# A change to a kernel

A Trainium2 kernel in Tile. Each change is traced through the code before it is run; then its result is given, and at the end why.

## The inputs

From the reference program:

~~~python
D_MODEL = 1024
BATCH = 1
SEQ = 1024
DEPTH = 1
DEC_BATCH = 8
DEC_SEQ = 4
PAST_LEN = 1024
PAGE_SIZE = 128
CHUNK = 128
A_GROUPS = 4
A_GROUP_DIM = 128
A_WIDTH = A_GROUPS * A_GROUP_DIM
HEAD_DIM = 64
KV_HEADS = 4
DIL_PAIRS = ((128, 1), (512, 4), (2048, 16))
N_DIL = len(DIL_PAIRS)
Q_HEADS = N_DIL * KV_HEADS
Q_W = Q_HEADS * HEAD_DIM
KV_W = KV_HEADS * HEAD_DIM
BAND = 128
MAX_WINDOW = 2048
C_WIDTH = 512
CONV_W = 3
D_FF = -(-(8 * D_MODEL) // (3 * 256)) * 256
EPS = 1e-6
SPLIT_SIZES = (A_WIDTH, A_WIDTH, Q_W, KV_W, KV_W, C_WIDTH, C_WIDTH, C_WIDTH, D_MODEL, D_MODEL, D_MODEL)
SPLIT_IDX = tuple(sum(SPLIT_SIZES[:i + 1]) for i in range(len(SPLIT_SIZES) - 1))
IN_W = sum(SPLIT_SIZES)
kernel_name = 'hybrid_gated_gmlp_dilated_conv_decoder_step'
_drawn_inputs = setup_inputs
def setup_inputs(seed: int = 0) -> dict:
    key = jax.random.key(seed)
    ks = jax.random.split(key, 24)
    f32 = jnp.float32
    def nrm(i, shape, scale):
        return jax.random.normal(ks[i], shape, f32) * scale
    win = min(MAX_WINDOW, PAST_LEN)
    return {
        'x_prompt': nrm(0, (BATCH, SEQ, D_MODEL), 1.0),
        'x_sample': nrm(1, (DEC_BATCH, DEC_SEQ, D_MODEL), 1.0),
        'cache_k_win': nrm(2, (DEPTH, DEC_BATCH, win, KV_HEADS, HEAD_DIM), 1.0),
        'cache_v_win': nrm(3, (DEPTH, DEC_BATCH, win, KV_HEADS, HEAD_DIM), 1.0),
        'state_conv': nrm(4, (DEPTH, DEC_BATCH, CONV_W - 1, C_WIDTH), 1.0),
        'g_pre_mix': 1.0 + nrm(5, (DEPTH, D_MODEL), 0.02),
        'g_post_mix': 1.0 + nrm(6, (DEPTH, D_MODEL), 0.02),
        'g_pre_ffn': 1.0 + nrm(7, (DEPTH, D_MODEL), 0.02),
        'g_post_ffn': 1.0 + nrm(8, (DEPTH, D_MODEL), 0.02),
        'w_in': nrm(9, (DEPTH, D_MODEL, IN_W), D_MODEL ** -0.5),
        'a_ln_g': 1.0 + nrm(10, (DEPTH, A_WIDTH), 0.02),
        'a_ln_b': nrm(11, (DEPTH, A_WIDTH), 0.02),
        'a_ws': nrm(12, (DEPTH, A_GROUPS, CHUNK, CHUNK), CHUNK ** -0.5),
        'a_bs': 1.0 + nrm(13, (DEPTH, A_GROUPS, CHUNK), 0.02),
        'c_conv_w': nrm(14, (DEPTH, CONV_W, C_WIDTH), CONV_W ** -0.5),
        'c_conv_b': nrm(15, (DEPTH, C_WIDTH), 0.02),
        'w_br_a': nrm(16, (DEPTH, A_WIDTH, D_MODEL), A_WIDTH ** -0.5),
        'w_br_b': nrm(17, (DEPTH, KV_W, D_MODEL), KV_W ** -0.5),
        'w_br_c': nrm(18, (DEPTH, C_WIDTH, D_MODEL), C_WIDTH ** -0.5),
        'b_gate': nrm(19, (DEPTH, 3 * D_MODEL), 0.02),
        'w_o': nrm(20, (DEPTH, D_MODEL, D_MODEL), D_MODEL ** -0.5),
        'w_ff_gate': nrm(21, (DEPTH, D_MODEL, D_FF), D_MODEL ** -0.5),
        'w_ff_up': nrm(22, (DEPTH, D_MODEL, D_FF), D_MODEL ** -0.5),
        'w_ff_down': nrm(23, (DEPTH, D_FF, D_MODEL), D_FF ** -0.5),
    }
def setup_inputs(seed=0):
    import zlib
    import numpy as np
    out = dict(_drawn_inputs(seed))
    spreads = {}
    factors = {'g_post_mix': 3.324,
     'g_pre_ffn': 3.443,
     'g_post_ffn': 56.138,
     'a_ln_g': 19.941,
     'a_ln_b': 20.26,
     'a_bs': 6.192,
     'c_conv_b': 4.378,
     'b_gate': 8.0}
    for name, (base, spread) in spreads.items():
        noise = np.random.default_rng([zlib.crc32(name.encode()), seed]).standard_normal(out[name].shape)
        drawn = base * np.exp(spread * noise) if base else spread * noise
        out[name] = jnp.asarray(drawn.astype(out[name].dtype))
    for name, factor in factors.items():
        out[name] = (out[name] * factor).astype(out[name].dtype)
    return out
~~~

## The kernel

This version passes the check below. Parts that the changes do not touch are left out, as marked.

~~~python
from contextlib import ExitStack, nullcontext
from itertools import chain
import concourse.bass as bass
import concourse.tile as tile
from concourse import mybir
from concourse._compat import with_exitstack
F32 = mybir.dt.float32
F32R = mybir.dt.float32r
AF = mybir.ActivationFunctionType
ALU = mybir.AluOpType
AX = mybir.AxisListType
P = 128
D = 1024
KD = D // P
TP = 1024
TS = 32
T = TP + TS
NB = 3
BW = T // NB
# ... lines 20 to 25 stand in the diff
FF = 2816
NF = FF // P
DIL = (1, 4, 16)
EPS = 1e-6
NEG = -1.0e30
REFETCH = 4
NKS = 672
SLOPES = [[2.0 ** (-8.0 * (g * NKV + h + 1) / 12.0) * DIL[g] for h in range(NKV)] for g in range(3)]
U_K, U_UA, U_Q, U_C, U_G = 0, 2, 6, 12, 24
U_BA, U_BC, U_BB = 48, 52, 56
U_O, U_FF = 58, 66
N_UNITS = U_FF + 3 * NF
def _unit_order():
    n = [(u, False) for u in range(U_G)]
    n[U_UA + 1] = (U_UA + 1, True)
    for br, u0 in enumerate((U_BA, U_BC)):
        for j in range(KD):
            n.append((U_G + br * 8 + j, False))
            if j % 2 == 0:
# ... lines 45 to 66 stand in the diff
        serial[0] += 1
# ... lines 68 to 73 stand in the diff
        if tag is None:
# ... lines 75 to 80 stand in the diff
            fill(t, src)
        return t
# ... lines 83 to 89 stand in the diff
    def split(x, hi, lo, eng=None):
        nc.scalar.copy(hi, x)
        (eng or nc.vector).tensor_tensor(out=lo, in0=x, in1=hi.bitcast(F32), op=ALU.subtract)
    def mm3(out, w, x, start, stop):
        nc.tensor.matmul(out, w[0], x[0], start=start, stop=False)
        nc.tensor.matmul(out, w[0], x[1], start=False, stop=False)
        nc.tensor.matmul(out, w[1], x[0], start=False, stop=stop)
    order = _unit_order()
    ready, fetched, pace = [], [0], [None]
    def load(n):
        raw = wp.tile([P, 1024], F32, tag="wr", name=nm("wr"), bufs=3)
        pace[0] = nc.sync.dma_start(out=raw, in_=i["w"][n])
        return raw
    def fill(out, in_):
        with tc.issue_after(pace[0].ins):
            nc.sync.dma_start(out=out, in_=in_)
# ... lines 106 to 112 stand in the diff
        split(raw, hi, lo, nc.gpsimd if U_O <= n < U_O + KD and not spare else None)
        return hi, lo
    def ahead(n):
        while len(ready) < n and fetched[0] < len(order):
            m, spare = order[fetched[0]]
            ready.append((m, fetch(m, spare)))
            fetched[0] += 1
    def unit(n, more=1):
        ahead(1 + more)
        m, halves = ready.pop(0)
        assert m == n, (m, n)
        return halves
    def bs(b):
        return slice(b * BW, (b + 1) * BW)
    ones = const("ones", [P, P])
    nc.vector.memset(ones, 1.0)
# ... lines 129 to 138 stand in the diff
        t = tmp("tb")[:, :w]
# ... lines 140 to 152 stand in the diff
            out = small([P, LW], "rstd", 1)[:, :w]
        nc.vector.transpose(out, t)
        return out
    vecs = const("vecs", [P, 72])
    nc.sync.dma_start(out=vecs, in_=i["vecs"])
    G_PM, G_QM, G_PF, G_QF, V_BG, V_CW, V_CB = 0, 8, 16, 24, 32, 56, 68
    def vec(off):
        return vecs[:, off : off + 1]
    h_hi = [U(F32R) for _ in range(KD)]
    h_lo = [U(F32R) for _ in range(KD)]
    def load_blk(src, parts=1, ts=None):
        ts = ts or [U() for _ in range(3)]
        for q in range(3):
            n = min(3, KD - 3 * q)
            step = n if parts == 1 else 1
            for c in range(0, n, step):
                nc.sync.dma_start(
                    out=ts[q][:, c * BW : (c + step) * BW], in_=src[:, 3 * q + c : 3 * q + c + step, :]
                )
        return ts
    def blk(ts, k):
        return ts[k // 3][:, (k % 3) * BW : (k % 3 + 1) * BW]
    def first_sums(xt):
        sums = []
        for q in range(2):
            ssum = small([P, LW], "ssum", 3)[:, :BW]
            for k in range(4 * q, 4 * q + 4):
                sq = ssum if k % 4 == 0 else tmp()[:, :BW]
                nc.scalar.activation(sq, blk(xt, k), AF.Square)
                if k % 4:
                    nc.vector.tensor_add(ssum, ssum, sq)
            sums.append(ssum)
        return sums
    def proj(w, b, ps):
        for k in range(KD):
            c = slice(k * P, (k + 1) * P)
            mm3(
                ps[:, :BW],
                (w[0][:, c], w[1][:, c]),
                (h_hi[k][:, bs(b)], h_lo[k][:, bs(b)]),
                k == 0,
                k == KD - 1,
# ... lines 195 to 203 stand in the diff
            return f(*args)
    def scale_in(b, xt, k0, k1):
        for k in range(k0, k1):
            x, hi, lo = blk(xt, k), h_hi[k][:, bs(b)], h_lo[k][:, bs(b)]
            with tc.issue_after(after[0]):
                last = nc.scalar.activation(hi, x, AF.Copy, scale=vec(G_PM + k))
            after[0] = last.ins
            nc.vector.scalar_tensor_tensor(
                out=lo, in0=x, scalar=vec(G_PM + k), in1=hi.bitcast(F32), op0=ALU.mult, op1=ALU.subtract
            )
    def rows_norm(b, xt):
        rstd(*then(first_sums, xt), out=rb[:, bs(b)], soon=False)
    xts = [[U() for _ in range(3)] for _ in range(NB)]
    claim(*xts[1], *xts[2])
    raw = [wp.tile([P, 1024], F32, tag="wr", name=nm("wr"), bufs=3)]
    for k in range(KD):
        if k % 4 == 0:
            cs = slice(k * P, (k + 4) * P)
            nc.sync.dma_start(out=raw[0][:, cs], in_=i["w"][U_K][:, cs])
        nc.sync.dma_start(out=blk(xts[0], k), in_=i["xT"][0][:, k, :])
    raw += [load(U_K + 1), load(U_UA)]
    w4 = [[wp.tile([P, 1024], F32R, tag=t, name=nm(t), bufs=3) for t in ("wh", "wl")]]
    for k in range(0, KD, 4):
        cs = slice(k * P, (k + 4) * P)
        then(split, raw[0][:, cs], w4[0][0][:, cs], w4[0][1][:, cs])
        scale_in(0, xts[0], k, k + 4)
    for q, (m, spare) in enumerate(order[1:4]):
        w4.append(then(fetch, m, spare, raw[q + 1] if q < 2 else None))
    fetched[0] = 4
    for b in (1, 2):
        load_blk(i["xT"][b], KD, xts[b])
    for b in range(NB):
# ... lines 236 to 243 left out
        for f in range(4):
            dst = (kT[f] if f < 2 else uT[f - 2])[:, bs(b)]
# ... lines 246 to 251 left out
    def wv_half(c):
        wv = []
        for k2 in range(KD // 2):
            raw = wp.tile([P, 1024], F32, tag="wr", name=nm("wr"), bufs=3)
            nc.sync.dma_start(out=raw[:, : 2 * HV], in_=i["wv"][c, k2])
            hi, lo = U(F32R), U(F32R)
# ... lines 258 to 261 left out
    hs = wp.tile([P, 1024], F32R, tag="wh", name=nm("wh"), bufs=3)
# ... lines 263 to 284 left out
    ps = psum("t")
# ... lines 286 to 384 left out
        for half in range(2):
# ... lines 386 to 395 left out
        ps = psum("s")
# ... lines 397 to 408 left out
    def regroup(dst, ps, g, b):
        d, n0, n = DIL[g], b * BW, PB[b]
# ... lines 411 to 439 left out
    for g in range(3):
# ... lines 441 to 468 left out
        for hp in range(2):
# ... lines 470 to 473 left out
            bias = U()[:, :512].rearrange("p (h k) -> p h k", h=2)
            fill(bias, i["bias"][f].rearrange("p (h k) -> p h k", h=2))
            ot = U(F32, TP)
            claim(ot)
            oT[g][hp] = ot
            po, late = [None], []
            def values(n, nk, pT):
                if n % 4 == 0:
                    po[0] = psum("o")
                for c in range(nk):
                    kb = n - nk + 1 + c
                    for h in range(2):
                        hd = (hp * 2 + h) * 64
                        at = (h * nk + c) * P
                        nc.tensor.matmul(
# ... lines 489 to 492 left out
                            stop=c == nk - 1,
                        )
                if n % 4 == 3:
                    nc.scalar.copy(ot[:, (n // 4) * 512 : (n // 4 + 1) * 512], po[0])
            for n in range(8):
                two = n > 0 if g == 0 else (n % 2 == 1 if g == 1 else False)
                nk = 2 if two else 1
                c0 = 0 if (two or g == 2) else P
# ... lines 501 to 507 stand in the diff
                    ps = pss[h][:, (n % 2) * 256 : (n % 2) * 256 + nk * P]
                    nc.tensor.matmul(
                        ps,
                        qT[hs_, n * P : (n + 1) * P],
                        kg[hp][hs_, k0 : k0 + nk * P],
# ... lines 513 to 515 left out
                    nc.vector.tensor_tensor_reduce(
                        out=pt[:, h, : nk * P],
                        in0=ps,
                        in1=bias[:, h, c0 : c0 + nk * P],
                        scale=1.0,
                        scalar=-3.0e38,
                        op0=ALU.add,
# ... lines 523 to 525 left out
                nc.vector.tensor_scalar(
                    out=nmax, in0=stg[:, n, hp * 2 : hp * 2 + 2], scalar1=-1.0, scalar2=None, op0=ALU.mult
                )
                for h in range(2):
                    sc = pt[:, h, : nk * P]
                    nc.scalar.activation(
# ... lines 532 to 534 left out
                        bias=nmax[:, h : h + 1],
                        accum_out=stg[:, n, 4 + hp * 2 + h : 5 + hp * 2 + h],
                    )
                tp = psum("t")
                for h in range(2):
                    for c in range(nk):
                        at = (h * nk + c) * P
                        last = nc.tensor.transpose(tp[:, at : at + P], pt[:, h, c * P : (c + 1) * P], ident)
                pT = tmp("tb")
                nc.vector.tensor_copy(pT[:, : 2 * nk * P], tp[:, : 2 * nk * P])
                late.append((n, nk, pT))
                if n % 2 and n > 1:
                    with tc.issue_after(last.ins):
                        for _ in range(2):
# ... lines 549 to 557 left out
                nc.scalar.dma_start(out=sd[k], in_=sv[:, :, k, :])
        else:
            sd = st_dram[:, 2, :].rearrange("(p i r) e -> r p i e", i=8, r=2)
            for r in range(2):
# ... lines 562 to 568 stand in the diff
        hp, bg = se // 2, se % 2
        msk = U()
        fill(msk[:, :NKS], i["maskS"][se])
        kv = [U() for _ in range(5)]
# ... lines 573 to 576 left out
        for _ in range(3):
            yield
        pa, pb = psum("s"), psum("s")
        for j in range(4):
            b = bg * 4 + j
            qb = qs[:, hp, b, :]
            r = slice(32 * j, 32 * j + 32)
# ... lines 584 to 587 left out
        m0 = small([P, 1], "m0")
        m = stS[:, 0, se : se + 1]
        nc.vector.tensor_tensor_reduce(
            out=s[:, :512], in0=pa, in1=msk[:, :512], scale=1.0, scalar=-3.0e38,
            op0=ALU.add, op1=ALU.max, accum_out=m0,
        )
        nc.vector.tensor_tensor_reduce(
            out=s[:, 512:NKS], in0=pb[:, :160], in1=msk[:, 512:NKS], scale=1.0, scalar=m0,
            op0=ALU.add, op1=ALU.max, accum_out=m,
        )
        nm_ = small([P, 1], "nms")
        nc.vector.tensor_scalar(out=nm_, in0=m, scalar1=-1.0, scalar2=None, op0=ALU.mult)
        nc.scalar.activation(
            s[:, :NKS], s[:, :NKS], AF.Exp, bias=nm_, accum_out=stS[:, 1, se : se + 1]
        )
        yield
        pT = U()
        tp = psum("t")
# ... lines 606 to 608 left out
        tp = psum("t")
# ... lines 610 to 613 left out
        yield
        po = psum("o")
        for j in range(4):
            r = slice(32 * j, 32 * j + 32)
# ... lines 618 to 623 left out
                )
            nc.tensor.matmul(
                po[r, :P], pT[:TS, 640 + 32 * j : 640 + 32 * j + 32], v_smp[:, hp * P : (hp + 1) * P],
                start=False, stop=True,
            )
        nc.scalar.copy(oS[:, se, :], po[:, :P])
        yield
    def branch_in(o0, nk):
        xs = []
        for k in range(nk):
            t = U()
            fill(t, outs[o0 + k])
            hi, lo = U(F32R), U(F32R)
            split(t, hi, lo)
            xs.append((hi, lo))
        return xs
    def mix_groups():
        sel_raw = U()[:12, : 6 * P]
# ... lines 642 to 646 left out
        yield
        mg = [stn[:, :, g, 0:4] for g in range(3)]
# ... lines 649 to 652 left out
        nc.vector.tensor_tensor(out=mx, in0=mg[0], in1=mg[1], op=ALU.max)
        nc.vector.tensor_tensor(out=mx, in0=mx, in1=mg[2], op=ALU.max)
        for g in range(3):
            nc.vector.tensor_tensor(out=rw[:, :, g * 4 : g * 4 + 4], in0=mg[g], in1=mx, op=ALU.subtract)
        nc.scalar.activation(rw, rw, AF.Exp)
        for g in range(3):
            dst = den if g == 0 else dtmp
            nc.vector.tensor_tensor(out=dst, in0=rw[:, :, g * 4 : g * 4 + 4], in1=dn[g], op=ALU.mult)
            if g:
                nc.vector.tensor_add(den, den, dtmp)
        nc.vector.reciprocal(den, den)
        for g in range(3):
            s = rw[:, :, g * 4 : g * 4 + 4]
            nc.vector.tensor_tensor(out=s, in0=s, in1=den, op=ALU.mult)
        yield
        yield
        rT = U(F32R, TP)[:12], U(F32R, TP)[:12]
        for half in range(2):
            tp = psum("t")
            for n in range(4):
                nc.tensor.transpose(tp[:12, n * P : (n + 1) * P], rw[:, half * 4 + n, :], ident)
            cols = slice(half * 512, (half + 1) * 512)
            split(tp[:12], rT[0][:, cols], rT[1][:, cols])
        yield
        ob = [U(), U()]
        for hp in range(2):
            for g in range(3):
                for half in range(2):
                    ps = psum("s")
                    for q in range(2):
                        nc.tensor.matmul(
                            ps,
                            sel12[:, (g * 2 + hp) * P : (g * 2 + hp + 1) * P],
                            rT[q][:, half * 512 : (half + 1) * 512],
# ... lines 687 to 690 left out
                    n0 = half * 512 // d
                    src = oT[g][hp].rearrange("p (c a) -> p a c", c=d)[:, n0 : n0 + 512 // d, :]
                    psv = ps.rearrange("p (a c) -> p a c", c=d)
                    dst = ob[hp][:, half * 512 : (half + 1) * 512]
# ... lines 695 to 701 stand in the diff
                        nc.vector.tensor_add(dst, dst, t5)
                yield
            nc.scalar.dma_start(out=outs[4 + hp][:, :TP], in_=ob[hp][:, :TP])
    def sample_sum():
        tp = psum("t")
        nc.tensor.transpose(tp[:4, :P], stS[:, 0, :], ident)
        nc.tensor.transpose(tp[:4, P : 2 * P], stS[:, 1, :], ident)
        sT = tmp()[:4, : 2 * P]
# ... lines 710 to 712 left out
        yield
        mxs = small([4, 4, 8], "mxs", 1)
        nc.vector.tensor_tensor(out=mxs, in0=mv4[:, :, 0, :], in1=mv4[:, :, 1, :], op=ALU.max)
        nc.vector.tensor_tensor(out=mxs, in0=mxs, in1=mv4[:, :, 2, :], op=ALU.max)
        ws = tmp()[:4, :P]
        nc.vector.memset(ws, 0.0)
        wv4 = ws.rearrange("p (j g x) -> p j g x", j=4, x=8)
        for g in range(3):
            nc.vector.tensor_tensor(out=wv4[:, :, g, :], in0=mv4[:, :, g, :], in1=mxs, op=ALU.subtract)
        nc.scalar.activation(ws, ws, AF.Exp)
        dsum = small([4, 4, 8], "dsum", 1)
        dt2 = small([4, 4, 8], "dt2", 1)
        for g in range(3):
            dst = dsum if g == 0 else dt2
            nc.vector.tensor_tensor(out=dst, in0=wv4[:, :, g, :], in1=dv4[:, :, g, :], op=ALU.mult)
            if g:
                nc.vector.tensor_add(dsum, dsum, dt2)
        nc.vector.reciprocal(dsum, dsum)
        for g in range(3):
            nc.vector.tensor_tensor(out=wv4[:, :, g, :], in0=wv4[:, :, g, :], in1=dsum, op=ALU.mult)
        yield
        tp = psum("t")
        nc.tensor.transpose(tp[:, :4], ws, ident[:4, :4])
        rS = small([P, 4], "rS", 1)
        nc.vector.tensor_copy(rS, tp[:, :4])
        for hp in range(2):
            yield
            ps = psum("t")
            for bg in range(2):
                se = hp * 2 + bg
                nc.vector.scalar_tensor_tensor(
                    out=oS[:, se, :], in0=oS[:, se, :], scalar=rS[:, se : se + 1], in1=hmask, op0=ALU.mult, op1=ALU.mult
                )
                nc.tensor.matmul(ps[:, bg * 16 : bg * 16 + 16], oS[:, se, :], selS, start=True, stop=True)
            obs = small([P, TS], "obs")
            nc.scalar.copy(obs, ps[:, :TS])
# ... lines 749 to 751 left out
    def conv(f, z, yb):
        nc.vector.tensor_mul(z, z, rb)
        zs = small([P, 8, 6], "zs")
        nc.vector.tensor_copy(zs[:, :, 0:2], cst[:, f])
        nc.vector.tensor_copy(zs[:, :, 2:6], z[:, TP:].rearrange("p (b t) -> p b t", t=4))
# ... lines 757 to 763 stand in the diff
            out=y[:, :TP], in0=z[:, :TP], scalar1=cw[2], scalar2=cb_, op0=ALU.mult, op1=ALU.add
        )
        ys = y[:, TP:].rearrange("p (b t) -> p b t", t=4)
        nc.vector.tensor_scalar(
            out=ys, in0=zs[:, :, 2:6], scalar1=cw[2], scalar2=cb_, op0=ALU.mult, op1=ALU.add
        )
        for s in (1, 2):
            nc.vector.scalar_tensor_tensor(
                out=y[:, s:TP], in0=z[:, : TP - s], scalar=cw[2 - s], in1=y[:, s:TP], op0=ALU.mult, op1=ALU.add
            )
            nc.vector.scalar_tensor_tensor(
                out=ys, in0=zs[:, :, 2 - s : 6 - s], scalar=cw[2 - s], in1=ys, op0=ALU.mult, op1=ALU.add
            )
            yield
# ... lines 778 to 781 left out
        yield
    attn = chain(mix_groups(), *(sample_set(se) for se in range(4)), sample_sum())
    taps = iter(())
    def tick():
        next(taps, None)
        next(attn, None)
    for f in range(4):
        z, yb = U(), U()
        for q, dst in enumerate((z, yb)):
            w = unit(U_C + 3 * f + q)
            for b in range(NB):
                ps = psum("mm")
                proj(w, b, ps)
                scaled(dst[:, bs(b)], ps, b)
                tick()
        if f == 3:
            xs_a = branch_in(0, 4)
        w = unit(U_C + 3 * f + 2)
        for b in range(NB):
            ps = psum("mm")
            proj(w, b, ps)
# ... lines 803 to 809 stand in the diff
        s = sig[:, bs(b)]
# ... lines 811 to 833 stand in the diff
        xs = branch_in(o0, 4) if br else xs_a
        for j in range(KD):
# ... lines 836 to 1013 stand in the diff
            a, x = acc[f][:, ts], x1[f][:, ts]
            nc.vector.scalar_tensor_tensor(
                out=a, in0=a, scalar=vec(G_QF + f), in1=r, op0=ALU.mult, op1=ALU.mult
            )
            (nc.vector if b == NB - 1 and f % 3 else nc.gpsimd).tensor_add(x, x, a)
            nc.sync.dma_start(out=o["yT"][:, f, ts], in_=x)
    sums = []
    for b, ts in enumerate(LB):
        w = ts.stop - ts.start
        before, sums = sums, [small([P, LW], "ssum", 3)[:, :w]]
        for f in range(KD):
            ps = ff_down(prev, ws, f, ts)
            a = acc[f][:, ts]
            last = nc.vector.tensor_tensor(out=a, in0=ps, in1=a, op=ALU.add)
            sq = tmp()[:, :w] if f else sums[0]
            nc.scalar.activation(sq, a, AF.Square)
            if f > 5 and b == NB - 1:
                sums.append(sq)
# ... lines 1032 to 1043 stand in the diff
    "v": (T, 256),
    "conv": (P, 4, 18),
    "av": (TS, AW),
}
def _shape_constants(np):
# ... lines 1049 to 1052 left out
    bias = np.full((6, P, 2, 2 * P), NEG)
    for g in range(3):
        for hp in range(2):
            for h in range(2):
                sl = SLOPES[g][hp * 2 + h]
                if g < 2:
                    bias[g * 2 + hp, :, h] = np.where((dist >= 0) & (dist <= P), -sl * dist, NEG)
                else:
                    bias[g * 2 + hp, :, h, :P] = np.where((q // 64 == k2 // 64) & (q >= k2), sl * (k2 - q), NEG)
# ... lines 1062 to 1103 left out
def _lay_out(np, a):
# ... lines 1105 to 1122 left out
    for f in range(NF):
        units += [cols(a["w_ff_gate"][0], f * P), cols(a["w_ff_up"][0], f * P)]
        units.append(a["w_ff_down"][0][f * P : (f + 1) * P])
    def fvec(v):
        return v.reshape(-1, P).T
    vecs = [fvec(a[n][0]) for n in ("g_pre_mix", "g_post_mix", "g_pre_ffn", "g_post_ffn")]
    bg = fvec(a["b_gate"][0])
    vecs.append(bg)
    vecs.append(a["c_conv_w"][0].reshape(3, 4, P).transpose(2, 1, 0).reshape(P, 12))
    vecs.append(fvec(a["c_conv_b"][0]))
    ws = a["a_ws"][0].transpose(2, 0, 1)
    ws_s = np.zeros((8, 4, 4, 8, 4), ws.dtype)
    for b in range(8):
        ws_s[b, :, :, b, :] = ws[:4, :, :4]
    pos = cache_positions()
    kc = a["cache_k_win"][0][:, pos].reshape(2, 4, 5, P, 2, P).transpose(4, 0, 5, 1, 2, 3)
    vc = a["cache_v_win"][0][:, pos].reshape(2, 4, 5, P, 2, P).transpose(4, 0, 3, 1, 2, 5)
    kv = [kc[:, :, :, :, :4], kc[:, :, :, :, 4], vc]
# ... lines 1141 to 1146 stand in the diff
        "vecs": np.concatenate(vecs, 1),
        "ln": np.stack([a["a_ln_g"][0], a["a_ln_b"][0], a["a_bs"][0].reshape(AW)]),
        "wsT": ws.reshape(P, AW),
        "wsS": ws_s.reshape(TS, 4 * TS),
        "cst": a["state_conv"][0].reshape(8, 2, 4, P).transpose(3, 2, 0, 1),
        "kv": kv.reshape(2, 2, P, 5, 1024).transpose(0, 1, 3, 2, 4),
    }
def kernel(**inputs):
# ... lines 1155 to 1170 left out
    y = r["out_yT"].transpose(2, 1, 0).reshape(T, D)
    k = r["out_kT"].T
    v = r["out_v"]
    conv = r["out_conv"].transpose(2, 1, 0).reshape(18, 512)
# ... lines 1175 to 1186 left out
~~~

## The check

Each version is built for the chip and then run in the instruction-level simulator with its race detector on. The run must end, and the outputs must be finite and agree with the reference within bounds. A version can fail by a data race, a semaphore race, a deadlock, NaN or inf, wrong values, a read of memory that it has not written, or a refusal by the build. The simulator fills memory that was never written with NaN and refuses most reads of bytes that still belong to an earlier tile. Tile gives a tile its slot at its first write; tiles of one tag take their slots in the order in which the code first writes them, while other ready work may be reordered; a deadlock over slots is found when the kernel is built.

## Change 1, to the kernel above

~~~diff
--- before.py
+++ after.py
@@ -20,6 +20,8 @@
 PB = (BW, BW, TP - 2 * BW)
 LB = (slice(0, 384), slice(384, 768), slice(768, T))
 LW = 384
+QW = T // 4
+QP = 288
 H = 64
 NKV = 4
 AW = 512
@@ -45,22 +47,19 @@
                 n.append((u0 + j // 2, False))
     n += [(u, False) for u in (U_G + 16, U_BB, *range(U_G + 17, U_G + 21), U_BB + 1, *range(U_G + 21, U_G + 24))]
     n += [(U_O + f, f >= REFETCH) for f in range(KD)]
-    n += [(U_O + f, False) for f in range(REFETCH)] * (NB - 1)
-    for f in range(0, NF, 2):
-        n += [(U_FF + 3 * (f + q // 2) + q % 2, f == 0 and q == 3) for q in range(4)]
-        if 0 < f < NF - 2:
-            n += [(U_FF + 3 * (f - 2 + q) + 2, False) for q in range(2)]
-    n += [(U_FF + 3 * f + 2, True) for f in range(NF - 4, NF)]
+    n += [(U_O + f, False) for f in range(REFETCH)] * 3
     return n
 @with_exitstack
 def tile_decoder_step(ctx: ExitStack, tc: tile.TileContext, i, o):
     nc = tc.nc
     SB, PS = bass.MemoryType.SB, bass.MemoryType.PSUM
     cp = ctx.enter_context(tc.tile_pool(name="cp", bufs=1))
-    up = ctx.enter_context(tc.tile_pool(name="up", bufs=35))
+    up = ctx.enter_context(tc.tile_pool(name="up", bufs=32))
     wp = ctx.enter_context(tc.tile_pool(name="wp", bufs=3))
     sp = ctx.enter_context(tc.tile_pool(name="sp", bufs=2))
-    pp = ctx.enter_context(tc.tile_pool(name="pp", bufs=2, space=PS))
+    front = ExitStack()
+    vp = front.enter_context(tc.tile_pool(name="vp", bufs=3))
+    pp = front.enter_context(tc.tile_pool(name="pp", bufs=2, space=PS))
     dp = ctx.enter_context(tc.tile_pool(name="dp", bufs=1, space=bass.MemoryType.DRAM))
     serial = [0]
     def nm(s):
@@ -68,6 +67,8 @@
         return f"{s}_{serial[0]}"
     def U(dt=F32, w=T):
         return up.tile([P, w], dt, tag="U", name=nm("U"))
+    def V(dt=F32):
+        return vp.tile([P, T], dt, tag="V", name=nm("V"))
     banks = {"mm": 2, "s": 4, "t": 1, "o": 1}
     turn = [0]
     def psum(tag=None):
@@ -75,6 +76,8 @@
             turn[0] += 1
             tag = ("mm", "s", "s")[turn[0] % 3]
         return pp.tile([P, 512], F32, tag=tag, name=nm(tag), bufs=banks[tag])
+    def norm_bank():
+        return psum("t")
     def const(name, shape, src=None, dt=F32):
         t = cp.tile(shape, dt, tag=name, name=name)
         if src is not None:
@@ -83,7 +86,7 @@
     def small(shape, tag, bufs=2, dt=F32):
         return sp.tile(shape, dt, tag=tag, name=nm(tag), bufs=bufs)
     def tmp(tag="ta"):
-        return small([P, 512], tag, 3)
+        return small([P, 2 * QW], tag, 3)
     def claim(*tiles):
         for t in tiles:
             nc.gpsimd.memset(t[:, :1].bitcast(F32), 0.0)
@@ -106,7 +109,8 @@
     def fetch(n, spare=False, raw=None):
         raw = raw or load(n)
         if spare:
-            hi, lo = U(F32R)[:, :1024], U(F32R)[:, :1024]
+            kept = U_O <= n < U_O + REFETCH + 2
+            hi, lo = (V(F32R) if kept else U(F32R))[:, :1024], (V(F32R) if n == U_O + REFETCH else U(F32R))[:, :1024]
         else:
             hi = wp.tile([P, 1024], F32R, tag="wh", name=nm("wh"), bufs=3)
             lo = wp.tile([P, 1024], F32R, tag="wl", name=nm("wl"), bufs=3)
@@ -129,10 +133,10 @@
     eps_t = const("eps_t", [P, 1])
     nc.vector.memset(eps_t, EPS)
     last = nc.scalar.activation(small([P, 12], "r4")[:, :4], ones[:, :4], AF.Square)
-    def rstd(*sums, out=None, soon=True, eps=None):
+    def rstd(*sums, out=None, soon=True):
         w = sums[0].shape[-1]
         n = w // 32
-        ps = psum("t")
+        ps = norm_bank()
         with tc.high_priority() if soon else nullcontext():
             for q, s in enumerate(sums):
                 nc.tensor.matmul(ps[:, :w], ones, s, start=q == 0, stop=q == len(sums) - 1)
@@ -140,13 +144,7 @@
         nc.vector.transpose(t, ps[:, :w])
         r = small([P, 12], "r4")[:, :n]
         tv = t.rearrange("p (c q) -> p c q", q=32)
-        if eps is None:
-            nc.scalar.activation(r, tv[:, :, 0], AF.Sqrt, bias=eps_t, scale=1.0 / D)
-        else:
-            nc.vector.scalar_tensor_tensor(
-                out=r, in0=tv[:, :, 0], scalar=1.0 / D, in1=eps, op0=ALU.mult, op1=ALU.add
-            )
-            nc.scalar.activation(r, r, AF.Sqrt)
+        nc.scalar.activation(r, tv[:, :, 0], AF.Sqrt, bias=eps_t, scale=1.0 / D)
         nc.vector.reciprocal(r, r)
         nc.vector.tensor_copy(tv, r.unsqueeze(2).to_broadcast([P, n, 32]))
         if out is None:
@@ -195,9 +193,9 @@
             )
     def scaled(out, ps, b):
         nc.vector.tensor_tensor(out=out, in0=ps[:, :BW], in1=rb[:, bs(b)], op=ALU.mult)
-    kT = [U(), U()]
+    kT = [V(), V()]
     uT = [U(), U()]
-    rb = U()
+    rb = V()
     after = [last.ins]
     def then(f, *args):
         with tc.issue_after(after[0]):
@@ -501,7 +499,7 @@
                 k0 = (n - nk + 1) * P
                 if n % 2 == 0:
                     pss = [psum("s"), psum("s")]
-                pt = tmp().rearrange("p (h k) -> p h k", h=2)
+                pt = tmp()[:, :512].rearrange("p (h k) -> p h k", h=2)
                 nmax = small([P, 2], "nmax", 4)
                 for h in range(2):
                     hs_ = slice(h * 64, (h + 1) * 64)
@@ -562,7 +560,7 @@
                 nc.scalar.dma_start(out=sd[r], in_=stg[r * 64 : (r + 1) * 64])
     selS = const("selS", [P, 16], i["selS"])
     stS = const("stS", [P, 2, 4])
-    oSt = U()
+    oSt = V()
     hmask = oSt[:, 512:640]
     oS = oSt[:, :512].rearrange("p (s e) -> p s e", s=4)
     def sample_set(se):
@@ -695,7 +693,7 @@
                     if g == 0:
                         nc.vector.tensor_tensor(out=dst, in0=ps, in1=oT[0][hp][:, half * 512 : (half + 1) * 512], op=ALU.mult)
                     else:
-                        t5 = tmp("tb")
+                        t5 = tmp("tb")[:, :512]
                         nc.vector.tensor_tensor(
                             out=t5.rearrange("p (a c) -> p a c", c=d), in0=psv, in1=src, op=ALU.mult
                         )
@@ -757,7 +755,7 @@
         nc.vector.tensor_copy(convo[:, f, 0:2], z[:, TP - 2 : TP])
         nc.vector.tensor_copy(convo[:, f, 2:18].rearrange("p (b t) -> p b t", t=2), zs[:, :, 4:6])
         yield
-        y = U()
+        y = V()
         cw = [vec(V_CW + 3 * f + t) for t in range(3)]
         cb_ = vec(V_CB + f)
         nc.vector.tensor_scalar(
@@ -803,7 +801,7 @@
             nc.vector.tensor_tensor(out=z[:, bs(b)], in0=ps[:, :BW], in1=z[:, bs(b)], op=ALU.mult)
             tick()
         taps = conv(f, z, yb)
-    mg_t = [[] for _ in range(NB)]
+    mg = []
     def gate_block(w, sig, v, b):
         ps = psum()
         proj(w, b, ps)
@@ -811,23 +809,22 @@
         scaled(s, ps, b)
         nc.scalar.activation(s, s, AF.Sigmoid, bias=vec(V_BG + v))
     def gate(u, v):
-        sig, w = U(), unit(u)
+        sig, w = V(), unit(u)
         for b in range(NB):
             gate_block(w, sig, v, b)
             tick()
         return sig
-    def merge(j, b, sig, w, xs, first=False):
-        ps = psum()
+    def merge(j, ts, sig, w, xs, first=False):
+        ps = psum()[:, : ts.stop - ts.start]
         nk = len(xs)
         for k in range(nk):
             c = ((j % (KD // nk)) * nk + k) * P
             mm3(
-                ps[:, :BW], (w[0][:, c : c + P], w[1][:, c : c + P]), (xs[k][0][:, bs(b)], xs[k][1][:, bs(b)]),
+                ps, (w[0][:, c : c + P], w[1][:, c : c + P]), (xs[k][0][:, ts], xs[k][1][:, ts]),
                 k == 0, k == nk - 1,
             )
-        dst = blk(mg_t[b], j)
-        s = sig[:, bs(b)]
-        nc.vector.tensor_tensor(out=dst if first else s, in0=ps[:, :BW], in1=s, op=ALU.mult)
+        dst, s = mg[j][:, ts], sig[:, ts]
+        nc.vector.tensor_tensor(out=dst if first else s, in0=ps, in1=s, op=ALU.mult)
         if not first:
             nc.vector.tensor_add(dst, dst, s)
     for br, (o0, u0, v0) in enumerate(((0, U_BA, 0), (6, U_BC, 16))):
@@ -836,178 +833,263 @@
             sig = gate(U_G + br * 8 + j, v0 + j)
             if j % 2 == 0:
                 wbr = unit(u0 + j // 2)
+            if br == 0:
+                mg.append(U())
             for b in range(NB):
-                if br == 0 and j % 3 == 0:
-                    mg_t[b].append(U())
-                merge(j, b, sig, wbr, xs, br == 0)
+                merge(j, bs(b), sig, wbr, xs, br == 0)
     xs = branch_in(4, 2)
-    for j in range(KD - 1):
+    for j in range(KD):
         sig = gate(U_G + 16 + j, 8 + j)
         if j % 4 == 0:
             wbr = unit(U_BB + j // 4)
-        for b in range(NB):
-            merge(j, b, sig, wbr, xs)
-    sig, w = U(), unit(U_G + 23)
+        if j < KD - 1:
+            for b in range(NB):
+                merge(j, bs(b), sig, wbr, xs)
+    def qs_(q):
+        return slice(q * QW, (q + 1) * QW)
+    def qblk(ts, k):
+        return ts[k // 4][:, (k % 4) * QW : (k % 4 + 1) * QW]
     mx_hi, mx_lo = [], []
-    for b in range(NB):
-        gate_block(w, sig, 15, b)
-        merge(KD - 1, b, sig, wbr, xs)
-        mx_hi.append([])
-        mx_lo.append([])
+    for q in range(4):
+        merge(KD - 1, qs_(q), sig, wbr, xs)
+        mx_hi.append([U(F32R), U(F32R)])
+        mx_lo.append([U(F32R), U(F32R)])
         for j in range(KD):
-            if j % 3 == 0:
-                mx_hi[b].append(U(F32R))
-                mx_lo[b].append(U(F32R))
-            split(blk(mg_t[b], j), blk(mx_hi[b], j), blk(mx_lo[b], j))
+            split(mg[j][:, qs_(q)], qblk(mx_hi[q], j), qblk(mx_lo[q], j))
     x1_dram = dp.tile([P, KD, T], F32, tag="x1_dram", name="x1_dram")
-    h2 = []
-    mixes = [None] * NB
-    held, sums2 = [], [None] * NB
-    def wo_mm(b, f0, f1):
+    mixes, held = [None] * 4, []
+    def wo_mm(q, f0, f1):
         if f0 == 0:
-            mixes[b] = [U(), U(), U()], small([P, LW], "ssum", 3)[:, :BW]
-            if b == 0:
-                claim(*mixes[b][0])
-        mix, ssum = mixes[b]
+            mixes[q] = [U(), U()], [U(), U()], small([P, LW], "ssum", 3)[:, :QP]
+            first = qblk(mixes[q - 1][0] if q else mx_hi[0], 0)[:, :1].bitcast(F32)
+            for t in (*mixes[q][0], *mixes[q][1]):
+                nc.gpsimd.tensor_copy(t[:, :1], first)
+            for c in range(2):
+                nc.sync.dma_start(out=mixes[q][1][c], in_=i["xQ"][q, c])
+        mix, _, ssum = mixes[q]
         for f in range(f0, f1):
-            if b == 0 or f < REFETCH:
+            if q == 0 or f < REFETCH:
                 w = unit(U_O + f)
                 if f >= REFETCH:
                     held.append(w)
             else:
                 w = held[f - REFETCH]
-            ps = psum()
+            ps = psum()[:, :QW]
             for k in range(KD):
                 c = slice(k * P, (k + 1) * P)
-                mm3(ps[:, :BW], (w[0][:, c], w[1][:, c]), (blk(mx_hi[b], k), blk(mx_lo[b], k)), k == 0, k == KD - 1)
-            nc.scalar.copy(blk(mix, f), ps[:, :BW])
-            sq = ssum if f == 0 else tmp()[:, :BW]
-            nc.scalar.activation(sq, ps[:, :BW], AF.Square)
-            if f:
-                nc.vector.tensor_add(ssum, ssum, sq)
-    def norm_in(b):
-        xts[b] = load_blk(i["xT"][b])
-        h2.append(([U(F32R) for _ in range(3)], [U(F32R) for _ in range(3)]))
-        claim(*h2[b][0], *h2[b][1])
-    rf = U()
-    def wo_norm(b):
-        mix, ssum = mixes[b]
-        r = rstd(ssum)
-        sums2[b] = small([P, LW], "ssum", 3)[:, :BW]
+                mm3(ps, (w[0][:, c], w[1][:, c]), (qblk(mx_hi[q], k), qblk(mx_lo[q], k)), k == 0, k == KD - 1)
+            nc.scalar.copy(qblk(mix, f), ps)
+            sq = ssum[:, :QW] if f == 0 else tmp()[:, :QW]
+            nc.scalar.activation(sq, ps, AF.Square)
+            if f == 0:
+                nc.scalar.activation(ssum[:, QW:], ps[:, : QP - QW], AF.Square)
+            else:
+                nc.vector.tensor_add(ssum[:, :QW], ssum[:, :QW], sq)
+    def wo_norm(q):
+        mix, x, ssum = mixes[q]
+        r = rstd(ssum)[:, :QW]
+        s2 = small([P, LW], "ssum", 3)[:, :QP]
         for f in range(KD):
-            t, hi, lo = blk(mix, f), blk(h2[b][0], f), blk(h2[b][1], f)
+            t = qblk(mix, f)
             nc.vector.scalar_tensor_tensor(
                 out=t, in0=t, scalar=vec(G_QM + f), in1=r, op0=ALU.mult, op1=ALU.mult
             )
-            nc.vector.tensor_add(t, t, blk(xts[b], f))
-            nc.scalar.activation(hi, t, AF.Copy, scale=vec(G_PF + f))
-            nc.vector.scalar_tensor_tensor(
-                out=lo, in0=t, scalar=vec(G_PF + f), in1=hi.bitcast(F32), op0=ALU.mult, op1=ALU.subtract
-            )
-            sq = tmp("tb")[:, :BW] if f else sums2[b]
+            nc.vector.tensor_add(t, t, qblk(x, f))
+            sq = tmp("tb")[:, :QW] if f else s2[:, :QW]
             nc.scalar.activation(sq, t, AF.Square)
-            if f:
-                nc.vector.tensor_add(sums2[b], sums2[b], sq)
+            if f == 0:
+                nc.scalar.activation(s2[:, QW:], t[:, : QP - QW], AF.Square)
+            else:
+                nc.vector.tensor_add(s2[:, :QW], s2[:, :QW], sq)
             if f % 2:
                 yield
-        for q in range(3):
-            n = min(3, KD - 3 * q)
+        for c in range(2):
             nc.scalar.dma_start(
-                out=x1_dram[:, 3 * q : 3 * q + n, bs(b)],
-                in_=mix[q][:, : n * BW].rearrange("p (f t) -> p f t", f=n),
+                out=x1_dram[:, 4 * c : 4 * c + 4, qs_(q)], in_=mix[c].rearrange("p (f t) -> p f t", f=4)
             )
-    def ff_norm(b):
-        rstd(sums2[b], out=rf[:, bs(b)], soon=False)
-    for b in range(NB):
-        if b:
-            norm_in(b - 1)
-            wo_mm(b, 0, 1)
-            part = wo_norm(b - 1)
-            for f in range(1, 6):
-                next(part, None)
-                wo_mm(b, f, f + 1)
-            wo_mm(b, 6, KD)
-            ff_norm(b - 1)
-        else:
-            wo_mm(b, 0, KD)
-    norm_in(2)
-    acc = [None] * KD
-    def ff_in(w, b):
-        ps = psum()
-        for k in range(KD):
-            c = slice(k * P, (k + 1) * P)
-            mm3(ps[:, :BW], (w[0][:, c], w[1][:, c]), (blk(h2[b][0], k), blk(h2[b][1], k)), k == 0, k == KD - 1)
-        return ps
-    def ff_gate(w, b):
-        ps = ff_in(w, b)
-        s = tmp()[:, :BW]
-        nc.vector.tensor_tensor(out=s, in0=ps[:, :BW], in1=rf[:, bs(b)], op=ALU.mult)
-        nc.scalar.activation(s, s, AF.Silu)
-        return s
-    def ff_mul(w, b, s, a):
-        ps = ff_in(w, b)
-        nc.vector.tensor_tensor(out=s, in0=ps[:, :BW], in1=s, op=ALU.mult)
-        split(s, a[0][:, bs(b)], a[1][:, bs(b)])
-    def ff_up(f):
-        wg, wu = unit(U_FF + 3 * f), unit(U_FF + 3 * f + 1)
-        a = U(F32R), U(F32R)
-        for b in range(NB):
-            ff_mul(wu, b, ff_gate(wg, b), a)
-        return a
-    def ff_up_first():
-        a = [(U(F32R), U(F32R)) for _ in range(2)]
-        w = [unit(U_FF), unit(U_FF + 1), unit(U_FF + 3), unit(U_FF + 4, 0)]
-        part = wo_norm(2)
-        for q in range(2):
-            for b in range(2):
-                ff_mul(w[2 * q + 1], b, ff_gate(w[2 * q], b), a[q])
-                next(part, None)
-        next(part, None)
-        ff_norm(2)
-        for q in range(2):
-            ff_mul(w[2 * q + 1], 2, ff_gate(w[2 * q], 2), a[q])
-        return a
+        r = rstd(s2)[:, :QW]
+        for f in range(KD):
+            nc.vector.scalar_tensor_tensor(
+                out=qblk(x, f), in0=qblk(mix, f), scalar=vec(G_PF + f), in1=r, op0=ALU.mult, op1=ALU.mult
+            )
+            if f % 2:
+                yield
+    sets = [[None] * 7, [None] * 7]
+    def halves(s):
+        (b11, b21), (b12, b22) = mixes[2 * s][1], mixes[2 * s + 1][1]
+        def put(n, x):
+            hi, lo = U(F32R), U(F32R)
+            split(x, hi, lo)
+            sets[s][n] = hi, lo
+        def sub(out, a, b):
+            nc.vector.tensor_tensor(out=out, in0=a, in1=b, op=ALU.subtract)
+        put(0, b11)
+        yield
+        put(1, b21)
+        yield
+        put(6, b22)
+        t3 = U()
+        sub(t3, b22, b12)
+        yield
+        put(3, t3)
+        sub(b12, b12, b11)
+        put(4, b12)
+        yield
+        sub(b22, b22, b12)
+        put(2, b22)
+        yield
+        sub(b21, b21, b22)
+        put(5, b21)
+        yield
+    def part(*gens):
+        for g in gens:
+            if next(g, 1) is None:
+                return
+    todo = []
+    for q in range(4):
+        for f in range(KD):
+            wo_mm(q, f, f + 1)
+            part(*todo)
+        todo.append(wo_norm(q))
+        if q % 2:
+            todo.append(halves(q // 2))
+    front.close()
+    wx = ctx.enter_context(tc.tile_pool(name="wx", bufs=1, reuse_waits="tile"))
+    pf = ctx.enter_context(tc.tile_pool(name="pf", bufs=4, space=PS, reuse_waits="tile"))
+    turns = {"wr": 0, "wh": 0, "wl": 0}
+    def ring(tag, dt=F32R):
+        turns[tag] += 1
+        if turns[tag] % 4 == 0:
+            return wx.tile([P, 1024], dt, tag=tag + "x", name=nm(tag), bufs=1)
+        return wp.tile([P, 1024], dt, tag=tag, name=nm(tag), bufs=3)
+    def pair():
+        return pf.tile([P, 1024], F32, tag="pair", name=nm("pair"), bufs=4)
+    def raw_unit(n):
+        t = ring("wr", F32)
+        nc.sync.dma_start(out=t, in_=i["w"][n])
+        return t
+    def halved(n0, n1):
+        r0, r1 = raw_unit(n0), raw_unit(n1)
+        a, b = slice(0, 512), slice(512, 1024)
+        def both(x):
+            hi, lo = ring("wh"), ring("wl")
+            split(x, hi, lo)
+            return (hi[:, a], lo[:, a]), (hi[:, b], lo[:, b])
+        def put(out, x, y, op):
+            nc.vector.tensor_tensor(out=out, in0=x, in1=y, op=op)
+        a11, a12 = both(r0)
+        s1 = tmp()[:, :512]
+        put(s1, r1[:, a], r1[:, b], ALU.add)
+        put(r1[:, a], r0[:, a], r1[:, a], ALU.subtract)
+        put(r0[:, a], s1, r0[:, a], ALU.subtract)
+        put(r0[:, b], r0[:, b], r0[:, a], ALU.subtract)
+        s2, s4 = both(r0)
+        h1 = U(F32R)
+        split(s1, h1[:, a], h1[:, b])
+        s3, a22 = both(r1)
+        return a11, a12, s2, s3, (h1[:, a], h1[:, b]), a22, s4
+    def product(ps, w, n, ss, start):
+        for e, s in enumerate(ss):
+            out = ps[:, e * 512 : e * 512 + QW]
+            for k in range(4):
+                c = slice(k * P, (k + 1) * P)
+                x = [t[:, k * QW : (k + 1) * QW] for t in sets[s][n]]
+                mm3(out, (w[n][0][:, c], w[n][1][:, c]), x, start and k == 0, k == 3)
+    def view(ps, ss):
+        return ps.rearrange("p (s t) -> p s t", s=2)[:, : len(ss), :QW]
+    def norm_bank():
+        return pair()
+    a_dram = dp.tile([NF, P, T], F32, tag="a_dram", name="a_dram")
+    def gate_up(f, w, ss, a):
+        n = len(ss)
+        av = a.rearrange("p (s h t) -> p s h t", s=2, h=2)[:, ss[0] : ss[0] + n]
+        def e(tag):
+            return tmp(tag).rearrange("p (s t) -> p s t", s=2)[:, :n]
+        def add(out, ps, y):
+            nc.vector.tensor_tensor(out=out, in0=view(ps, ss), in1=y, op=ALU.add)
+        p1, u2, u3, t22 = e("ta"), e("tb"), e("ta"), e("tb")
+        A, B = pair(), pair()
+        product(A, w, 0, ss, True)
+        nc.scalar.copy(p1, view(A, ss))
+        product(B, w, 2, ss, True)
+        add(u2, B, p1)
+        product(A, w, 1, ss, False)
+        nc.scalar.activation(av[:, :, 0], view(A, ss), AF.Silu)
+        C, E = pair(), pair()
+        product(C, w, 3, ss, True)
+        add(u3, C, u2)
+        product(E, w, 4, ss, True)
+        add(t22, E, u3)
+        product(C, w, 5, ss, False)
+        t21 = e("ta")
+        add(t21, C, u2)
+        nc.vector.tensor_tensor(out=av[:, :, 0], in0=t21, in1=av[:, :, 0], op=ALU.mult)
+        product(E, w, 6, ss, False)
+        add(av[:, :, 1], E, u2)
+        nc.scalar.activation(av[:, :, 1], av[:, :, 1], AF.Silu)
+        nc.vector.tensor_tensor(out=av[:, :, 1], in0=t22, in1=av[:, :, 1], op=ALU.mult)
+    def spill(f, a):
+        nc.scalar.dma_start(out=a_dram[f], in_=a)
+    for g in todo[:-2]:
+        for _ in g:
+            pass
+    w = halved(U_FF, U_FF + 1)
+    a = U()
+    gate_up(0, w, (0,), a)
+    for g in todo[-2:]:
+        for _ in g:
+            pass
+    gate_up(0, w, (1,), a)
+    spill(0, a)
+    for f in range(1, NF):
+        w = halved(U_FF + 3 * f, U_FF + 3 * f + 1)
+        a = U()
+        gate_up(f, w, (0, 1), a)
+        spill(f, a)
+    acc = [U() for _ in range(KD)]
+    turn[0] = 0
+    half = [None]
+    def bank():
+        turn[0] += 1
+        if turn[0] % 2:
+            half[0] = pair()
+            return half[0][:, :512]
+        return half[0][:, 512:]
+    def a_in(f):
+        t = U()
+        nc.sync.dma_start(out=t, in_=a_dram[f])
+        hi, lo = U(F32R), U(F32R)
+        split(t, hi, lo)
+        return hi, lo
+    def down_unit(f):
+        r = raw_unit(U_FF + 3 * f + 2)
+        hi, lo = ring("wh"), ring("wl")
+        split(r, hi, lo)
+        return hi, lo
     def ff_down(aa, ws, f, ts):
-        ps = psum()
         c = slice(f * P, (f + 1) * P)
         n = len(aa)
-        out = ps[:, : ts.stop - ts.start]
+        out = bank()[:, : ts.stop - ts.start]
         for k in range(n):
             mm3(out, (ws[k][0][:, c], ws[k][1][:, c]), (aa[k][0][:, ts], aa[k][1][:, ts]), k == 0, k == n - 1)
         return out
-    prev = ff_up_first()
-    for f0 in range(2, NF, 2):
-        cur = [ff_up(f0), ff_up(f0 + 1)]
-        if f0 == NF - 2:
-            prev += cur
-            break
-        ws = [unit(U_FF + 3 * (f0 - 2 + q) + 2) for q in range(2)]
+    nxt = [(a_in(f), down_unit(f)) for f in range(2)]
+    for f0 in range(0, NF - 4, 2):
+        cur = nxt
+        nxt = [(a_in(f), down_unit(f)) for f in range(f0 + 2, f0 + 4)]
         for f in range(KD):
-            if f0 == 2:
-                acc[f] = U()
             for b in range(NB):
-                ps = ff_down(prev, ws, f, bs(b))
+                ps = ff_down([x for x, _ in cur], [y for _, y in cur], f, bs(b))
                 a = acc[f][:, bs(b)]
-                if f0 == 2:
+                if f0 == 0:
                     nc.scalar.copy(a, ps)
                 else:
                     nc.vector.tensor_tensor(out=a, in0=ps, in1=a, op=ALU.add)
-        prev = cur
-    ws = [unit(U_FF + 3 * f + 2) for f in range(NF - 4, NF)]
+    nxt += [(a_in(f), down_unit(f)) for f in range(NF - 2, NF)]
+    prev, ws = [x for x, _ in nxt], [y for _, y in nxt]
     x1 = [U() for _ in range(KD)]
     for f in range(KD):
         nc.sync.dma_start(out=x1[f], in_=x1_dram[:, f, :])
-    epsf = []
-    for ts in LB:
-        w = ts.stop - ts.start
-        t = tmp("tb")[:, :w]
-        nc.vector.transpose(t, rf[:, ts])
-        e = small([P, 12], "epsf", 3)[:, : w // 32]
-        tv = t.rearrange("p (c q) -> p c q", q=32)[:, :, 0]
-        nc.vector.tensor_tensor(out=e, in0=tv, in1=tv, op=ALU.mult)
-        nc.vector.reciprocal(e, e)
-        nc.vector.tensor_scalar(out=e, in0=e, scalar1=EPS, scalar2=None, op0=ALU.mult)
-        epsf.append(e)
     def finish(b, r, f0, f1):
         ts = LB[b]
         for f in range(f0, f1):
@@ -1032,12 +1114,12 @@
             elif f:
                 nc.vector.tensor_add(sums[0], sums[0], sq)
             if f == 1 and b:
-                r = rstd(*before, soon=False, eps=epsf[b - 1])
+                r = rstd(*before, soon=False)
         if b:
             finish(b - 1, r, 0, 6)
             with tc.issue_after(last.ins):
                 finish(b - 1, r, 6, KD)
-    finish(NB - 1, rstd(*sums, soon=False, eps=epsf[NB - 1]), 0, KD)
+    finish(NB - 1, rstd(*sums, soon=False), 0, KD)
 _OUTS = {
     "yT": (P, KD, T),
     "kT": (256, T),
@@ -1141,6 +1223,7 @@
     kv = np.concatenate([t.reshape(2, 2, P, -1) for t in kv], 3)
     return {
         "xT": x.reshape(NB, BW, KD, P).transpose(0, 3, 2, 1),
+        "xQ": x.reshape(4, QW, 2, 4, P).transpose(0, 2, 4, 3, 1).reshape(4, 2, P, T),
         "w": np.stack(units),
         "wv": np.concatenate([w_in[:, 512:1024], w_in[:, 2048:2304]], 1)
         .reshape(KD // 2, 2, P, 2, 384).transpose(3, 0, 2, 1, 4).reshape(2, KD // 2, P, 768),
~~~

### Trace

1. The diff, in order.
 - `_unit_order` loses the FFN units and gets three refetch passes of `U_O`..`U_O+3`.
 - `up` drops from 35 to 32 slots; a new `vp` has 3, opened with `pp` on `front`. `V()` holds kT, rb, oSt, y, sig and kept weights.
 - `norm_bank` is split out, `tmp` becomes 528 floats, and `rstd` loses `eps`.
 - Merges move to `mg` rows; the last one runs in quarters of 264 tokens.
 - `wo_mm`/`wo_norm` run per quarter and `halves` once per two quarters, with input `xQ`.
 - After `front.close()`: pools `wx` and `pf`, `halved`, `gate_up` (seven products), spill to `a_dram`, then a down pass with `acc`.

2. Algebra of `gate_up`. A11, A12 are the gate's two K halves and A21, A22 the up's. `s1` = A21+A22; `r1[:, a]` becomes S3 = A11−A21; `r0[:, a]` becomes S2 = S1−A11; `r0[:, b]` becomes S4 = A12−S2. A11 and A12 are split by `both(r0)` before being overwritten. In `halves`, n=0 is B11, 1 is B21, 6 is B22, 3 is B22−B12, 4 is T1 = B12−B11, 2 is T2 = B22−T1, 5 is B21−T2.
 `A` gives P1 then P1+P2 = gate, group 0. `u2` = P1+S2·T2. `u3` adds S3·T3; `t22` adds S1·T1: up, group 1. `C` gains A22(B21−T2), and with u2 gives up, group 0. `E` gains S4·B22, and with u2 gives gate, group 1. All four agree with Winograd's form, and `av` index (s, h) is quarter 2s+h, as `mixes[2*s]` and `mixes[2*s+1]` supply.

3. PSUM accumulation after a read. `product(A, w, 1, ss, False)` continues a bank that ScalarE has read. The two sets lie at columns 0 and 512, one 2 KiB bank each, so their opening flags clear separate zero regions. The Trainium skill's PSUM page allows a synchronised read in mid-group; the dependence on the same tile orders the read against the next matmul. Four pairs take 8 banks; before the close, `pp` has 2+4+1+1 = 8. Closed by the chip's rule.

4. `rstd` at width 288. Is the pad written? At f=0 `ssum[:, QW:]` takes Square of `ps[:, :24]`, so columns 264..287 are finite; later adds touch 264 only. 288/32 = 9 blocks, whole. `s2` gets the same. The redefined `norm_bank` is a closure cell, so calls after it use `pair()`. `ssum` needs at most ssum(q+1), ssum(q), s2(q): three slots, three given.

5. Removing `eps=`. Formerly h2 lacked the rstd factor, hence the adjusted epsilon. Now `wo_norm` multiplies by `r = rstd(s2)` before `halves`, so plain EPS is right. Per-token scaling commutes with nothing left over.

6. Generators. `part` advances one yield. wo_norm yields 8 times. q=1 consumes norm 0's eight; q=2 finishes it and takes norm 1's eight; q=3 takes halves(0)'s six at f=0..5, then two yields of norm 2. `todo[:-2]` finishes norm 2; norm 3 and halves(1) run between the two f=0 calls. `sets[1]` is full before `gate_up(0, w, (1,), a)`.

7. `up` slots, 32. Before q=0: mg 8 + mx 16 + xs 4 = 28. In wo q=0: mx 16, held weights 8 halves minus 3 in V = 5, mixes 4: 25. In q=3 with halves(0): mx 4 + held 5 + x0, x1 4 + quarter 2's 4 + quarter 3's 4 = 21. Then puts 0, 1, 6 and t3 make 28; put 3 gives 30, t3 goes 29; b11 goes 28; put 4 gives 30; b12 goes 29; put 2 gives 31; b22 goes 30; put 5 gives 32. Is 32 exactly the limit? Yes, and b21 then goes. Steady gate_up: 28 + h1 + a, with two spare for rotation. At the end: acc 8 + x1 8 + 4 pairs 8 + one t = 25.

8. `vp` slots, 3. kT, kT, rb first. rb lives until the last gate; oSt until `sample_sum` ends; y or sig takes the third. At f=3's conv, sig 0 is first written, then y on a later tick: y waits for sig 0, whose remaining writes and merge do not need y; sig 1 waits for y, whose taps do not need sig 1. Kept weights (hi of `U_O+4`, its lo, hi of `U_O+5`) take all three, fetched from `unit(U_O+3)` in `wo_mm(0, 3, 4)`, after every merge and every use of rb. No cycle appears, provided kT has ended when oSt and the first y need slots. Whether lines 584 to 587 still read kT for the sample keys is not printed; the printed part does not settle that.

9. Rings. Every fourth tile goes to `wx`, so four consecutive tiles occupy three `wp` slots and one `wx` slot. halved keeps three wh/wl; the down pass keeps cur 2 + nxt 2 = 4, and the last nxt is 4 after cur ends. Space: `wx` 3 × 4096 = 12288 bytes against vp's freed 3 × 4224 = 12672; 32+3 slots equal the old 35; tmp grows by 384 bytes in all, less the epsf tiles.

10. New reads. `xQ` reshapes to (4, 2, P, 1056) as [q, c, p, k·264+t], matching `qblk`. The claim copies `first` from a written column, on GpSimd, SBUF to SBUF, before the DMA. `mg[j]` is written by all three blocks at br=0 before quarters are split. `a_dram[f]` is spilled whole before `a_in`; `x1_dram` is written for each quarter before `x1` loads; both are tracked tiles. VectorE ops take one PSUM input each.

11. `bank()` alternates halves of a pair while `rstd` may take another; four pairs exist, so no half is starved. Unit order: `assert m == n` holds, since q=0 asks 0..7 and q=1..3 ask 0..3.

12. Weighing. The algebra, padding, slot peaks and bank counts close. The riskiest place is the three-slot `vp` ring; the kept-weights part closes by fetch order, and the kT part rests on unprinted lines. The forecast is that the check is met, with a slot deadlock as the main alternative.

Verdict before the run: it passes the check (chance of passing: 72 in 100).

### Result

The version deadlocked.

~~~text
DeadlockException: Deadlock detected!
Tile U_810_5685 (needed by I-5687, InstTensorTensor from kernel.py::95) is waiting for a slot of tag 'U' of pool 'up' (bufs=32); all of that tag's slots are held by U_10_91, U_11_92, U_12_93, U_13_94, U_14_95, U_15_96, U_16_97, U_17_98, U_2_83, U_3_84, U_4_85, U_5_86, U_6_87, U_709_4683, U_720_4817, U_734_4954, U_745_5085, U_759_5222, U_770_5353, U_784_5490, U_795_5621, U_7_88, U_800_5666, U_801_5667, U_803_5672, U_804_5673, U_806_5678, U_807_5679, U_808_5682, U_809_5684, U_8_89, U_9_90.
Tile wh_842_6050 (needed by I-6052, InstTensorCopy from kernel.py::94) is waiting for a slot of tag 'wh' of pool 'wp' (bufs=3); all of that tag's slots are held by wh_813_5691, wh_826_5830, wh_836_5963.
Tile wr_864_6320 (needed by I-6321, InstDMACopy from kernel.py::104) is waiting for a slot of tag 'wr' of pool 'wp' (bufs=3); all of that tag's slots are held by wr_841_6048, wr_848_6100, wr_858_6233.
Tile s_838_5967 (needed by I-5968, InstMatmult from kernel.py::97) is waiting for a slot of tag 's' of pool 'pp' (bufs=4); all of that tag's slots are held by s_821_5782, s_822_5797, s_831_5915, s_832_5930.
Tile mm_840_6021 (needed by I-6022, InstMatmult from kernel.py::97) is waiting for a slot of tag 'mm' of pool 'pp' (bufs=2); all of that tag's slots are held by mm_823_5812, mm_833_5945.
If the tiles on a line above must be live at the same time, raise bufs= for their tag or give some of them another tag.
  line 1251, in kernel: with tile.TileContext(nc) as tc:
~~~

## Why change 1 failed

Another version passed the same check. Against the failing version (the hunks that bear on the fault; 3 others are left out):

~~~diff
--- before.py
+++ after.py
@@ -626,10 +626,10 @@
             )
         nc.scalar.copy(oS[:, se, :], po[:, :P])
         yield
-    def branch_in(o0, nk):
+    def branch_in(o0, nk, raw=V):
         xs = []
         for k in range(nk):
-            t = U()
+            t = raw()
             fill(t, outs[o0 + k])
             hi, lo = U(F32R), U(F32R)
             split(t, hi, lo)
@@ -793,7 +793,7 @@
                 scaled(dst[:, bs(b)], ps, b)
                 tick()
         if f == 3:
-            xs_a = branch_in(0, 4)
+            xs_a = branch_in(0, 4, U)
         w = unit(U_C + 3 * f + 2)
         for b in range(NB):
             ps = psum("mm")
~~~

Tag `U` of pool `up` is one slot short at the second `branch_in`, the call `xs = branch_in(o0, 4) if br else xs_a` with `br` = 1. The holders sort by their serials. `U_2` to `U_17` are the 16 tiles of `h_hi` and `h_lo`, which every later `proj` reads. `U_709` to `U_795` are the eight rows of `mg`. The rest follow the pattern raw, hi, lo: pairs 800/801, 803/804 and 806/807, then raw `U_808` and hi `U_809`. That is 16 + 8 + 6 + 2 = 32 of 32.

The 33rd is `U_810`, the `lo` that `split` writes in I-5687. It also reads `U_808`, so the raw tile cannot be released first. The pairs wait for merges, `mg` and `h` are read later still, and nothing frees a slot. The `wh`, `wr`, `s` and `mm` lines are likely knock-on waits.

In the passing kernel the same moment needs 16 + 9 (`mg_t`) + 8 + 1 + `rb` = 35 of 35.

The repair's `raw=V` moves the raw tile to `vp`, leaving 16 + 8 + 8 = 32, a real cure. `branch_in(0, 4, U)` keeps the first call in `up`, where `mg` is still empty. The rule is the one stated under the check: a tile gets its slot at its first write, here I-5687.

On a chip. The build stops while the instructions are being ordered, so no program exists and nothing reaches a chip.

The trace in hindsight. Step 7 failed: "Before q=0: mg 8 + mx 16 + xs 4 = 28." It began the count of `up` after the gates had finished and never visited `branch_in(6, 4)`, where `h_hi` and `h_lo` (16) and all eight `mg` rows are live. It assumed the peak lay in the new quarter code. The printed lines gave it: `t = U()`, then `hi, lo = U(F32R), U(F32R)` four times, so 16 + 8 + 8 + 1 = 33 against `bufs=32`.

Step 9's "32+3 slots equal the old 35" compares bytes, but a slot of `vp` cannot serve tag `U`. Moving `rb` out saved one tile and `mg` one more, against three slots removed. Step 12 named a slot deadlock as the alternative but placed it in the `vp` ring.

Step 3 closed accumulation into a bank already read and stopped by the chip's rule only. Whether the builder has a check of its own on such a group was not considered, and nothing printed here settles it.

To carry over. When a change lowers the `bufs` of a tag and moves some of its tiles to another pool, recount the tag's live tiles at every place that still draws from it, including unchanged helpers such as `branch_in`, and count a source tile as live until the write that reads it.
